# Four-layer hybrid of stick-breaking attention, convolution, gated linear attention and feed-forward blocks

A Trainium2 kernel in Tile, and a series of changes to it. Each change is traced through the code, then its result is given.

The kernel keeps the residual in two tiles `h[t]` of 128 rows and runs eight phases: a mixer and a feed-forward block for each of four layers. Weights stream in the order of `plan` through `nc.sync` into `raw`, are split by the Scalar and Vector engines into `hi` and `lo`, and enter TensorE as three float32r products that accumulate in the `acc` and `wk` tiles of PSUM. After each phase `finish` adds the normalised result to `h[t]` and, unless the phase is the last, normalises it again, transposes it and spreads it into `xth` and `xtl` for the next phase. Temporaries share the 20 places of `slots`, weights the rings of `RAW` and `RING` places. Dependences traced from reads and writes of tiles supply the semaphores, and `tc.issue_after` and the priorities shape the order of issue.

## The inputs

The reference program's inputs, by name, type and shape:

~~~text
x: float32 [1, 256, 1024]
norm_gains: float32 [4, 4, 1024]
sb_w_qkv: float32 [2, 1024, 3072]
sb_w_o: float32 [2, 1024, 1024]
conv_w_in: float32 [1, 1024, 3072]
conv_w: float32 [1, 3, 1024]
conv_w_out: float32 [1, 1024, 1024]
gla_w_in: float32 [1, 1024, 3088]
gla_w_gate_up: float32 [1, 16, 512]
gla_b_gate: float32 [1, 512]
gla_head_norm: float32 [1, 4, 256]
gla_w_o: float32 [1, 1024, 1024]
ffn_w_up: float32 [4, 1024, 4096]
ffn_w_down: float32 [4, 4096, 1024]
~~~

## The kernel

This version passes the check below.

~~~python
from contextlib import ExitStack
import numpy as np
import concourse.bass as bass
import concourse.tile as tile
from concourse import mybir
from concourse._compat import with_exitstack
F32 = mybir.dt.float32
F32R = mybir.dt.float32r
I32 = mybir.dt.int32
AF = mybir.ActivationFunctionType
ALU = mybir.AluOpType
PSUM = bass.MemoryType.PSUM
P = 128
D = 1024
UNIT = 1024
KT = D // P
SEQ = 256
NT = SEQ // P
DFF = 4096
DEPTH = 4
EPS = 1e-6
NEG = -1.0e30
LEVELS = [64, 32, 16, 8, 4, 2, 1]
HEADS = 4
NP = 8
C_ID, C_TRI, C_MSK, C_A = 0, 128, 256, 512
C_END = C_A + 16 * 128
M_LEV, M_DIAG, M_END = 0, 7 * 64, 7 * 64 + 128
def shape_constants():
    cf = np.zeros((P, C_END), np.float32)
    i = np.arange(P)
    cf[:, C_ID:C_ID + P] = np.eye(P)
    cf[:, C_TRI:C_TRI + P] = np.where(i[:, None] >= i[None, :], -1.0, 0.0)
    cf[:, C_MSK:C_MSK + P] = np.where(i[:, None] >= i[None, :], NEG, 0.0)
    cf[:, C_MSK + P:C_MSK + 2 * P] = cf[:, C_MSK:C_MSK + P]
    ci = np.zeros((P, M_END), np.int32)
    j, t = i[:, None], i[None, :]
    for n, s in enumerate(LEVELS):
        mid = (t // (2 * s)) * (2 * s) + s
        up = (t >= mid) & (j >= mid) & (j <= t)
        low = (t < mid) & (j > t) & (j < mid)
        for c in (C_A, C_A + 8 * P):
            cf[:, c + n * P:c + (n + 1) * P] = (up | low).astype(np.float32)
        uppers = i[(i // s) % 2 == 1]
        same = (i[:, None] // (2 * s)) == (uppers[None, :] // (2 * s))
        lower = ((i // s) % 2 == 0)[:, None]
        ci[:, M_LEV + n * 64:M_LEV + (n + 1) * 64] = (same & lower).astype(np.int32)
    cf[:, C_A + 7 * P:C_A + 8 * P] = (j > t).astype(np.float32)
    cf[:, C_A + 15 * P:C_A + 16 * P] = (j <= t).astype(np.float32)
    ci[:, M_DIAG:M_DIAG + P] = np.eye(P, dtype=np.int32)
    return cf, ci
@with_exitstack
def hybrid_kernel(ctx: ExitStack, tc: tile.TileContext, x, norm_gains, sb_w_qkv, sb_w_o,
                  conv_w_in, conv_w, conv_w_out, gla_w_in, gla_w_gate_up, gla_b_gate,
                  gla_head_norm, gla_w_o, ffn_w_up, ffn_w_down, const_f, const_i, out,
                  phases=None, LA=6, RAW=5, RING=9, SLOTS=20, HP=400, AP=200, EP=200, XP=-40, TP=(400, -80),
                  F1=5.9, F2=1.3, G0=2.0, G1=2.0, LAG=4, PS=2, STILL=15,
                  DEC=([(0, 0), (0, 1), (0, 2), (0, 3), (1, 3), (1, 0)], [(1, 1), (1, 2)])):
    nc = tc.nc
    all_phases = []
    for l in range(DEPTH):
        all_phases += [(("sb", "conv", "gla")[l % 3], l), ("ffn", l)]
    if phases is None:
        phases = all_phases
    def pool(name, bufs, **kw):
        return ctx.enter_context(tc.tile_pool(name=name, bufs=bufs, **kw))
    cp = pool("const", 1)
    rawp = pool("raw", RAW)
    hip = pool("hi", RING)
    lop = pool("lo", RING)
    slots = pool("slots", SLOTS)
    smp = pool("sm", 16)
    accp = pool("accp", 3, space=PSUM)
    wkp = pool("wkp", 2, space=PSUM)
    cnt = [0]
    def nm(s):
        cnt[0] += 1
        return f"{s}{cnt[0]}"
    def T(pl, shape, dt, tag):
        return pl.tile(shape, dt, tag=tag, name=nm(tag))
    def small(n=1):
        return T(smp, [P, 8], F32, "sm")[:, 0:n]
    def acc_tile():
        return T(accp, [P, 1024], F32, "acc")
    def wk_tile():
        return T(wkp, [P, 512], F32, "wk")
    def slot(shape=(P, 1024), dt=F32):
        return T(slots, list(shape), dt, "s")
    def scratch():
        return slot()
    def mm(o, l, r, start, stop):
        nc.tensor.matmul(out=o, lhsT=l, rhs=r, start=start, stop=stop, skip_group_check=True)
    nc.scalar.preload_act_table_set("natural_log_exp_and_others")
    h = []
    xv = x.rearrange("b (t p) d -> (b t) p d", p=P)
    for t in range(NT):
        ht = T(cp, [P, D], F32, f"h{t}")
        h.append(ht)
    for cs in (slice(0, 512), slice(512, D)):
        nc.sync.dma_start(out=h[0][:, cs], in_=xv[0][:, cs])
    cfl = T(cp, [P, C_A], F32, "cf")
    nc.scalar.dma_start(out=cfl[:, 0:P], in_=const_f[:, 0:P])
    ident = cfl[:, C_ID:C_ID + P]
    cr = T(cp, [P, C_A], F32R, "cr")
    ident_r, tri_r, msk_r = cr[:, C_ID:C_ID + P], cr[:, C_TRI:C_TRI + P], cr[:, C_MSK:C_MSK + 2 * P]
    mones = T(cp, [P, P], F32, "mones")
    nc.vector.memset(mones, -1.0)
    ones_r = T(cp, [P, P], F32R, "onesr")
    nc.vector.tensor_copy(out=ones_r, in_=mones)
    mhalf = T(cp, [P, 8], F32, "mhalf")
    nc.vector.memset(mhalf, -0.5)
    plan = []
    index = {}
    def add(key, w, k0, n, c0, b):
        a = UNIT // b
        for j in range(n // a):
            index[(key, j)] = len(plan)
            plan.append(((key, j), rows(w, k0 + j * a, a, c0, b), b))
    def rows(w, k0, n, c0, c):
        return w[k0 * P:(k0 + n) * P, c0:c0 + c].rearrange("(a p) c -> p a c", p=P)
    XG = 2
    for kind, l in phases:
        if kind == "ffn":
            for g in range(8):
                if g < XG:
                    if g == 0:
                        for j in range(4):
                            for gg in range(XG):
                                add((l, "up", gg, j), ffn_w_up[l], 2 * j, 2, 512 * gg, 512)
                else:
                    for k in range(2):
                        add((l, "up", g, k), ffn_w_up[l], 0, 8, 512 * g + 256 * k, 256)
                if g >= 2:
                    add((l, "dn", g - 2), ffn_w_down[l], 4 * (g - 2), 4, 0, 1024)
            for g in (6, 7):
                add((l, "dn", g), ffn_w_down[l], 4 * g, 4, 0, 1024)
        elif kind == "sb":
            w = sb_w_qkv[l // 3]
            add((l, "v"), w, 0, 8, 2048, 1024)
            for g in range(4):
                add((l, "q", g), w, 0, 8, 256 * g, 256)
                add((l, "k", g), w, 0, 8, 1024 + 256 * g, 256)
            add((l, "o"), sb_w_o[l // 3], 0, 8, 0, 1024)
        elif kind == "conv":
            w = conv_w_in[0]
            add((l, "b"), w, 0, 8, 0, 1024)
            for g in range(4):
                add((l, "c", g), w, 0, 8, 1024 + 256 * g, 256)
                add((l, "u", g), w, 0, 8, 2048 + 256 * g, 256)
            add((l, "o"), conv_w_out[0], 0, 8, 0, 1024)
        else:
            w = gla_w_in[0]
            add((l, "v"), w, 0, 8, 1024, 1024)
            for i in range(2):
                for g in range(2):
                    add((l, "qk"[i], g), w, 0, 8, 512 * i + 256 * g, 256)
            add((l, "g"), w, 0, 8, 2048, 1024)
            add((l, "o"), gla_w_o[0], 0, 8, 0, 1024)
    ready = {}
    emitted = [0]
    last = {}
    def emit_upto(n):
        while emitted[0] < min(n, len(plan)):
            key, view, b = plan[emitted[0]]
            raw = T(rawp, [P, UNIT], F32, "raw")
            last["weights"] = nc.sync.dma_start(out=raw.rearrange("p (a b) -> p a b", b=b), in_=view).ins
            hi = T(hip, [P, UNIT], F32R, "hi")
            lo = T(lop, [P, UNIT], F32R, "lo")
            for j in range(PS):
                cs = slice(j * UNIT // PS, (j + 1) * UNIT // PS)
                nc.scalar.copy(out=hi[:, cs], in_=raw[:, cs])
                nc.vector.tensor_tensor(out=lo[:, cs], in0=raw[:, cs], in1=hi[:, cs].bitcast(F32), op=ALU.subtract)
            ready[key] = (hi.rearrange("p (a b) -> p a b", b=b), lo.rearrange("p (a b) -> p a b", b=b))
            emitted[0] += 1
    def need(key, j=0):
        emit_upto(index[(key, j)] + 1 + LA)
        return ready[(key, j)]
    gains = {}
    def gain(l, i, eng=None):
        if (l, i) not in gains:
            gt = slot()
            (eng or nc.sync).dma_start(out=gt, in_=norm_gains[l:l + 1, i, :].broadcast_to([P, D]))
            gains[(l, i)] = gt
        return gains[(l, i)]
    def split(hi, lo, src):
        nc.scalar.copy(out=hi, in_=src)
        nc.vector.tensor_tensor(out=lo, in0=src, in1=hi.bitcast(F32), op=ALU.subtract)
    def rstd_of(ss, n=1, more=None):
        r = small(n)
        v = small(n)
        if more is None:
            nc.gpsimd.tensor_scalar(out=v, in0=ss, scalar1=EPS, scalar2=None, op0=ALU.add)
        else:
            nc.gpsimd.tensor_scalar(out=v, in0=ss, scalar1=more, scalar2=EPS, op0=ALU.add, op1=ALU.add)
        nc.gpsimd.tensor_tensor(out=r, in0=v, in1=mhalf[:, 0:n], op=ALU.pow)
        return r
    def sumsq(src):
        ss = small()
        nc.scalar.activation(out=scratch()[:, 0:src.shape[1]], in_=src, func=AF.Square, scale=1.0 / 32.0, accum_out=ss)
        return ss
    def add_norm(accs, l, i, t, dst=None):
        g = gain(l, i)
        ag = scratch()
        ss = []
        c = 0
        for a in accs:
            cs = slice(c, c + a.shape[1])
            c += a.shape[1]
            ss.append(sumsq(a))
            nc.vector.tensor_tensor(out=ag[:, cs], in0=a, in1=g[:, cs], op=ALU.mult)
        r = rstd_of(ss[0], 1, *ss[1:])
        for n, cs in enumerate([slice(0, D)] if dst is None else [slice(0, 512), slice(512, D)]):
            nc.vector.scalar_tensor_tensor(out=h[t][:, cs], in0=ag[:, cs], scalar=r, in1=h[t][:, cs], op0=ALU.mult, op1=ALU.add)
            if dst is not None:
                (nc.sync, nc.scalar)[n].dma_start(out=dst[:, cs], in_=h[t][:, cs])
    xth = T(cp, [P, KT, SEQ], F32R, "xth")
    xtl = T(cp, [P, KT, SEQ], F32R, "xtl")
    def transposes(src, dst, n):
        for j in range(n):
            nc.tensor.transpose(out=dst[:, j * P:(j + 1) * P], in_=src[:, j * P:(j + 1) * P], identity=ident)
    def pre_norm(l, i, t, first=False):
        g = gain(l, i)
        xn = scratch()
        if first:
            r = rstd_of(sumsq(h[t][:, 0:512]), 1, sumsq(h[t][:, 512:D]))
        else:
            ss = sumsq(h[t])
            nc.vector.tensor_tensor(out=xn, in0=h[t], in1=g, op=ALU.mult)
            r = rstd_of(ss)
        for half in range(2):
            cs = slice(half * 512, (half + 1) * 512)
            xh = xn[:, cs]
            if first:
                nc.vector.scalar_tensor_tensor(out=xh, in0=h[t][:, cs], scalar=r, in1=g[:, cs], op0=ALU.mult, op1=ALU.mult)
            else:
                nc.vector.tensor_scalar(out=xh, in0=xh, scalar1=r, scalar2=None, op0=ALU.mult)
        return xn
    def turned(xn, t):
        ws = [wk_tile() for _ in range(2)]
        for half, w in enumerate(ws):
            transposes(xn[:, half * 512:], w, 4)
        return ws
    def spread(ws, t):
        for half, w in enumerate(ws):
            wv = w.rearrange("p (a b) -> p a b", b=P)
            sl = (slice(None), slice(4 * half, 4 * half + 4), slice(t * P, (t + 1) * P))
            split(xth[sl], xtl[sl], wv)
    def banks(acc):
        return [acc[:, 0:512], acc[:, 512:1024]]
    def x_stat(acc, lh, ll, units, first, last):
        for _ in x_stat_steps(acc, lh, ll, units, first, last):
            pass
    def x_stat_steps(acc, lh, ll, units, first, last):
        nk = len(units)
        for k, ws in enumerate(units):
            st, sp = first and k == 0, last and k == nk - 1
            for n, (wh, wl) in enumerate(ws):
                mm(acc[n], lh[k], wh, st, False)
            for n, (wh, wl) in enumerate(ws):
                mm(acc[n], lh[k], wl, False, False)
            for n, (wh, wl) in enumerate(ws):
                mm(acc[n], ll[k], wh, False, sp)
            yield 0.65 * len(ws)
    def xs(t):
        ts = slice(t * P, (t + 1) * P)
        return [xth[:, k, ts] for k in range(KT)], [xtl[:, k, ts] for k in range(KT)]
    def wide(key, j):
        hi, lo = need(key, j)
        return [(hi[:, 0, n * 512:(n + 1) * 512], lo[:, 0, n * 512:(n + 1) * 512]) for n in range(2)]
    def x_proj_steps(acc, t, key):
        lh, ll = xs(t)
        for j in range(KT):
            yield from x_stat_steps(banks(acc), lh[j:], ll[j:], [wide(key, j)], j == 0, j == KT - 1)
    def x_proj(t, key):
        acc = acc_tile()
        for _ in x_proj_steps(acc, t, key):
            pass
        return acc
    def w_stat_steps(o, key):
        for k in range(KT):
            hi, lo = need(key, k // 4)
            for j in range(2):
                cs = slice(j * P, (j + 1) * P)
                oj = o[:, j * SEQ:(j + 1) * SEQ]
                mm(oj, hi[:, k % 4, cs], xth[:, k, :], k == 0 and j == 0, False)
                mm(oj, hi[:, k % 4, cs], xtl[:, k, :], False, False)
                mm(oj, lo[:, k % 4, cs], xth[:, k, :], False, k == KT - 1)
            yield 0.65
    def w_stat(o, key):
        for _ in w_stat_steps(o, key):
            pass
    class Fill:
        def __init__(self, *gens):
            self.gens = list(gens)
        def __call__(self, us=None):
            while self.gens and (us is None or us > 0.15):
                try:
                    us_ = next(self.gens[0])
                    if us is not None:
                        us -= us_
                except StopIteration:
                    self.gens.pop(0)
    def u_pair():
        return slot((P, 4, SEQ), F32R), slot((P, 4, SEQ), F32R)
    def out_proj_steps(l, us, finish):
        for t in range(NT):
            acc = acc_tile()
            ts = slice(t * P, (t + 1) * P)
            for j in range(KT):
                yield from x_stat_steps(banks(acc), [us[j // 4][0][:, j % 4, ts]], [us[j // 4][1][:, j % 4, ts]],
                                        [wide((l, "o"), j)], j == 0, j == KT - 1)
            finish([acc], t)
    def out_proj(l, us, finish):
        Fill(out_proj_steps(l, us, finish))()
    def ffn(l, finish, final=False):
        us = {}
        accs = [None, None]
        parts = {}
        def up_x():
            prs = [u_pair() for _ in range(XG)]
            for g in range(XG):
                us[g] = prs[g]
            for t in range(NT):
                acc = acc_tile()
                lh, ll = xs(t)
                for k in range(4):
                    un = [need((l, "up", g, k)) for g in range(XG)]
                    ws = [[(hi[:, a, :], lo[:, a, :]) for hi, lo in un] for a in range(2)]
                    x_stat(banks(acc), lh[2 * k:], ll[2 * k:], ws, k == 0, k == 3)
                r = scratch()
                nc.scalar.activation(out=r, in_=acc, func=AF.Relu)
                s = scratch()
                nc.vector.tensor_tensor(out=s, in0=r, in1=r, op=ALU.mult)
                for g in range(XG):
                    w = wk_tile()
                    transposes(s[:, g * 512:], w, 4)
                    sl = (slice(None), slice(0, 4), slice(t * P, (t + 1) * P))
                    split(us[g][0][sl], us[g][1][sl], w.rearrange("p (a b) -> p a b", b=P))
        def up_w(g):
            us[g] = u_pair()
            for k in range(2):
                w = wk_tile()
                w_stat(w, (l, "up", g, k))
                rs = scratch()
                r, s = rs[:, 0:512], rs[:, 512:1024]
                nc.scalar.activation(out=r, in_=w, func=AF.Relu)
                nc.vector.tensor_tensor(out=s, in0=r, in1=r, op=ALU.mult)
                hi = us[g][0][:, 2 * k:2 * k + 2, :].rearrange("p a b -> p (a b)")
                lo = us[g][1][:, 2 * k:2 * k + 2, :].rearrange("p a b -> p (a b)")
                nc.scalar.activation(out=hi, in_=r, func=AF.Square)
                nc.vector.tensor_tensor(out=lo, in0=s, in1=hi.bitcast(F32), op=ALU.subtract)
        def down(g, ts_):
            for k in range(4):
                for t in ts_:
                    if accs[t] is None:
                        accs[t] = acc_tile()
                        parts[t] = banks(accs[t])
                        if final and t == NT - 1:
                            parts[t][1] = acc_tile()[:, 0:512]
                    sl = slice(t * P, (t + 1) * P)
                    x_stat(parts[t], [us[g][0][:, k, sl]], [us[g][1][:, k, sl]], [wide((l, "dn", g), k)],
                           g == 0 and k == 0, g == 7 and k == 3)
        up_x()
        for g in range(XG, 8):
            up_w(g)
            if g >= 2:
                down(g - 2, (0, 1))
        for t in range(NT):
            if final and t == NT - 1:
                for n in range(2):
                    for g in (6, 7):
                        for k in range(4):
                            sl = slice(t * P, (t + 1) * P)
                            x_stat(parts[t][n:], [us[g][0][:, k, sl]], [us[g][1][:, k, sl]],
                                   [wide((l, "dn", g), k)[n:n + 1]], False, g == 7 and k == 3)
            else:
                down(6, (t,))
                down(7, (t,))
            finish(parts[t] if final and t == NT - 1 else [accs[t]], t)
    def padded():
        qpad = []
        for i in range(4):
            q = slot((P, 2, 2, SEQ), F32R)
            nc.gpsimd.memset(q.bitcast(F32), 0.0)
            qpad.append(q)
        return qpad
    def sb(l, finish):
        qpad = early.pop() if early else padded()
        vs = []
        if l == 0:
            accs = [acc_tile() for _ in range(NT)]
            gens = [x_proj_steps(accs[t], t, (l, "v")) for t in range(NT)]
            for j in range(KT + LAG):
                for t in range(NT):
                    if 0 <= j - LAG * t < KT:
                        next(gens[t])
        for t in range(NT):
            acc = accs[t] if l == 0 else x_proj(t, (l, "v"))
            v = slot()
            if t == 0:
                nc.vector.tensor_copy(out=v, in_=acc)
            else:
                nc.scalar.copy(out=v, in_=acc)
            vs.append(v)
        us = [u_pair(), u_pair()]
        def qk_steps(g, res):
            w = wk_tile()
            yield from w_stat_steps(w, (l, "q", g))
            qs = []
            wv = w.rearrange("p (a b) -> p a b", b=SEQ)
            with tc.high_priority(offset=EP):
                for j in range(2):
                    q = qpad[(2 * g + j) % 4]
                    for hd in range(2):
                        rs = slice(64 * hd, 64 * hd + 64)
                        nc.scalar.activation(out=q[rs, 0, hd, :], in_=wv[rs, j, :], func=AF.Copy, scale=0.125)
                        nc.vector.scalar_tensor_tensor(out=q[rs, 1, hd, :], in0=wv[rs, j, :], scalar=0.125,
                                                       in1=q[rs, 0, hd, :].bitcast(F32), op0=ALU.mult, op1=ALU.subtract)
                    qs.append(q)
            w = wk_tile()
            yield from w_stat_steps(w, (l, "k", g))
            k = slot((P, 2, 512), F32R)
            with tc.high_priority(offset=EP):
                split(k[:, 0, :], k[:, 1, :], w)
            res[g] = (qs, k)
        def logits(pairs):
            res = []
            for q, k in pairs:
                z = acc_tile()
                z0, z1 = z[:, 0:512], z[:, 512:768]
                z0v = z0.rearrange("p (a b) -> p a b", b=SEQ)
                mm(z0v[:, :, 0:P], ident_r, msk_r.rearrange("p (a b) -> p a b", b=P), True, False)
                mm(z1, ident_r, msk_r, True, False)
                for a, b in ((0, 0), (0, 1), (1, 0)):
                    mm(z0, k[:, a, 0:P], q[:, b, :, :].rearrange("p a b -> p (a b)"), False, False)
                for a, b in ((0, 0), (0, 1), (1, 0)):
                    mm(z1, k[:, a, P:2 * P], q[:, b, :, P:2 * P], False, False)
                res.append((z, scratch()[:, 0:768], scratch()[:, 0:768], slot((P, 768), F32R), slot((P, 768), F32R)))
            for z, a, sp, sh, sl in res:
                nc.scalar.activation(out=a, in_=z[:, 0:768], func=AF.Abs)
            for z, a, sp, sh, sl in res:
                nc.scalar.activation(out=a, in_=a, func=AF.Exp, scale=-1.0)
            for z, a, sp, sh, sl in res:
                nc.scalar.activation(out=a, in_=a, func=AF.Ln, bias=1.0)
                nc.vector.scalar_tensor_tensor(out=sp, in0=z[:, 0:768], scalar=0.0, in1=a, op0=ALU.max, op1=ALU.add)
            for z, a, sp, sh, sl in res:
                nc.scalar.copy(out=sh, in_=sp)
                nc.vector.tensor_tensor(out=sl, in0=sp, in1=sh.bitcast(F32), op=ALU.subtract)
            return [(z, sh, sl) for z, a, sp, sh, sl in res]
        def suffix(zs):
            wts = []
            for z, sh, sl in zs:
                z0, z1 = z[:, 0:512], z[:, 512:768]
                z0v = z0.rearrange("p (a b) -> p a b", b=SEQ)
                for n, s in enumerate((sh, sl)):
                    s1 = s[:, 512:768]
                    mm(z1, tri_r, s1, False, n == 1)
                    mm(z0, tri_r, s[:, 0:512], False, False)
                    mm(z0v[:, :, P:2 * P], ones_r, s1.rearrange("p (a b) -> p a b", b=P), False, n == 1)
                wt = scratch()[:, 0:768]
                nc.scalar.activation(out=wt, in_=z[:, 0:768], func=AF.Exp)
                wts.append((z, wt))
            return wts
        def mixed(pr, zw):
            z, wt = zw
            o = z[:, 768:1024]
            for hd in range(2):
                rows_ = slice(64 * hd, 64 * hd + 64)
                vc = slice(pr * P + 64 * hd, pr * P + 64 * hd + 64)
                mm(o[rows_, 0:SEQ], vs[0][:, vc], wt[:, hd * SEQ:(hd + 1) * SEQ], True, False)
                mm(o[rows_, P:SEQ], vs[1][:, vc], wt[:, 512 + hd * P:512 + (hd + 1) * P], False, True)
            split(us[pr // 4][0][:, pr % 4, :], us[pr // 4][1][:, pr % 4, :], o)
        rest_of_constants()
        qkv = {}
        Fill(qk_steps(0, qkv))()
        proj = out_proj_steps(l, us, finish)
        for g in range(4):
            qs, k = qkv[g]
            fill = Fill(qk_steps(g + 1, qkv)) if g < 3 else Fill(proj)
            with tc.high_priority(offset=AP):
                zs = logits([(qs[0], k[:, :, 0:SEQ]), (qs[1], k[:, :, SEQ:512])])
            fill(F1)
            with tc.high_priority(offset=XP):
                ws = suffix(zs)
            fill(F2)
            with tc.high_priority(offset=AP):
                mixed(2 * g, ws[0])
            fill(None if g < 3 else 0)
            with tc.high_priority(offset=AP):
                mixed(2 * g + 1, ws[1])
        fill()
    def conv(l, finish):
        cw = T(cp, [P, 3, KT], F32, "cw")
        with tc.issue_after(last["weights"]):
            nc.sync.dma_start(out=cw, in_=conv_w[0].rearrange("i (k p) -> p i k", p=P))
        bt = [slot((P, 4, SEQ)) for _ in range(2)]
        bs = []
        for t in range(NT):
            acc = x_proj(t, (l, "b"))
            b = scratch()
            nc.scalar.copy(out=b, in_=acc)
            bs.append(b)
        def turn(t):
            for half in range(2):
                w = wk_tile()
                transposes(bs[t][:, half * 512:], w, 4)
                nc.vector.tensor_copy(out=bt[half][:, :, t * P:(t + 1) * P], in_=w.rearrange("p (a b) -> p a b", b=P))
        turn(0)
        us = [u_pair(), u_pair()]
        for g in range(4):
            w = wk_tile()
            w_stat(w, (l, "c", g))
            cs = scratch()
            c, y = cs[:, 0:512], cs[:, 512:1024]
            nc.scalar.copy(out=c, in_=w)
            if g == 0:
                turn(1)
            w = wk_tile()
            w_stat(w, (l, "u", g))
            hp = slot((P, 2, SEQ + 2))
            nc.gpsimd.memset(hp[:, :, 0:2], 0.0)
            nc.vector.tensor_tensor(out=hp[:, :, 2:SEQ + 2], in0=w.rearrange("p (a b) -> p a b", b=SEQ),
                                    in1=c.rearrange("p (a b) -> p a b", b=SEQ), op=ALU.mult)
            for j in range(2):
                f = 2 * g + j
                yj = y[:, j * SEQ:(j + 1) * SEQ]
                nc.scalar.activation(out=yj, in_=hp[:, j, 0:SEQ], func=AF.Copy, scale=cw[:, 0, f:f + 1])
                for i in (1, 2):
                    nc.vector.scalar_tensor_tensor(out=yj, in0=hp[:, j, i:i + SEQ], scalar=cw[:, i, f:f + 1],
                                                   in1=yj, op0=ALU.mult, op1=ALU.add)
            btv = bt[g // 2][:, 2 * (g % 2):2 * (g % 2) + 2, :].rearrange("p a b -> p (a b)")
            yb = scratch()[:, 0:512]
            nc.vector.tensor_tensor(out=yb, in0=y, in1=btv, op=ALU.mult)
            sl = (slice(None), slice(2 * (g % 2), 2 * (g % 2) + 2), slice(None))
            split(us[g // 2][0][sl].rearrange("p a b -> p (a b)"), us[g // 2][1][sl].rearrange("p a b -> p (a b)"), yb)
        out_proj(l, us, finish)
    def gla(l, finish):
        dma = nc.sync.dma_start
        wg = slot((P, 512))
        nc.gpsimd.memset(wg, 0.0)
        dma(out=wg[0:16, :], in_=gla_w_gate_up[0])
        dma(out=wg[32:33, :], in_=gla_b_gate)
        alr = slot((P, KT, 16))
        dma(out=alr, in_=rows(gla_w_in[0], 0, 8, 3072, 16))
        alw = [slot((P, KT, P), F32R) for _ in range(2)]
        for a in alw:
            nc.gpsimd.memset(a.bitcast(F32), 0.0)
        split(alw[0][:, :, 0:16], alw[1][:, :, 0:16], alr)
        amats = []
        for t in range(NT):
            st = slot((P, 8 * P))
            dma(out=st, in_=const_f[:, C_A + 8 * P * t:C_A + 8 * P * (t + 1)])
            am = slot((P, 8 * P), F32R)
            nc.vector.tensor_copy(out=am, in_=st)
            amats.append(am.rearrange("p (a b) -> p a b", b=P))
        vs = []
        for t in range(NT):
            acc = x_proj(t, (l, "v"))
            v = slot()
            nc.scalar.copy(out=v, in_=acc)
            vs.append(v)
        w = wk_tile()
        for k in range(KT):
            mm(w[:, 0:SEQ], alw[0][:, k, :], xth[:, k, :], k == 0, False)
            mm(w[:, 0:SEQ], alw[0][:, k, :], xtl[:, k, :], False, False)
            mm(w[:, 0:SEQ], alw[1][:, k, :], xth[:, k, :], False, k == KT - 1)
        alT = slot((P, SEQ))
        with tc.high_priority(offset=AP):
            nc.scalar.copy(out=alT, in_=w[:, 0:SEQ])
            nc.gpsimd.memset(alT[32:33, :], 1.0)
        qk4 = [slot((P, HEADS, SEQ)) for _ in range(2)]
        def qk_unit(i, g):
            w = wk_tile()
            yield from w_stat_steps(w, (l, ("q", "k")[i], g))
            o = qk4[i][:, 2 * g:2 * g + 2, :].rearrange("p a b -> p (a b)")
            if i == 0:
                nc.scalar.activation(out=o, in_=w, func=AF.Copy, scale=float(P) ** -0.5)
            else:
                nc.vector.tensor_copy(out=o, in_=w)
        Fill(qk_unit(0, 0))()
        ghl = [slot((P, NT, 512), F32R) for _ in range(2)]
        with tc.high_priority(offset=AP):
            w = acc_tile()
            for t in range(NT):
                mm(w[:, t * 512:(t + 1) * 512], alT[:, t * P:(t + 1) * P], wg, True, True)
            a, lg = scratch(), scratch()
            nc.scalar.activation(out=a, in_=w, func=AF.Abs)
            nc.scalar.activation(out=a, in_=a, func=AF.Exp, scale=-1.0)
            nc.scalar.activation(out=a, in_=a, func=AF.Ln, bias=1.0)
            nc.vector.scalar_tensor_tensor(out=lg, in0=w, scalar=0.0, in1=a, op0=ALU.min, op1=ALU.subtract)
            split(*(g.rearrange("p a b -> p (a b)") for g in ghl), lg)
        es = {}
        def decays(t, pr):
            acc = acc_tile()
            av = acc.rearrange("p (h l b) -> p h l b", h=HEADS, l=2)
            for hd in range(HEADS):
                for n in range(2):
                    mm(av[:, hd, :, :], ghl[n][:, t, hd * P:(hd + 1) * P], amats[t][:, 2 * pr:2 * pr + 2, :], n == 0, n == 1)
            e = slot()
            nc.scalar.activation(out=e, in_=acc, func=AF.Exp, scale=1.0 / 16.0)
            es[(t, pr)] = e.rearrange("p (h l b) -> p h l b", h=HEADS, l=2)
        fill = Fill(qk_unit(0, 1), qk_unit(1, 0), qk_unit(1, 1))
        fill(5.2)
        for t, pr in DEC[0]:
            decays(t, pr)
            fill(1.4)
        fill()
        cif = slot((P, M_END), I32)
        dma(out=cif, in_=const_i)
        hn = slot()
        dma(out=hn, in_=gla_head_norm.rearrange("a h d -> a (h d)").broadcast_to([P, D]))
        q4, k4 = qk4
        def diagonal(t):
            ts = slice(t * P, (t + 1) * P)
            pt = slot((P, HEADS, P))
            nc.gpsimd.memset(pt, 0.0)
            w = wk_tile()
            for hd in range(HEADS):
                mm(w[:, hd * P:(hd + 1) * P], k4[:, hd, ts], q4[:, hd, ts], True, True)
            dm = cif[:, M_DIAG:M_DIAG + P].rearrange("p (a b) -> p a b", a=1).broadcast_to([P, HEADS, P])
            nc.vector.copy_predicated(out=pt, mask=dm, data=w.rearrange("p (a b) -> p a b", b=P))
            return pt
        def weigh(t, pr):
            ts = slice(t * P, (t + 1) * P)
            ev = es[(t, pr)]
            for lv in range(2):
                n = 2 * pr + lv
                e = ev[:, :, lv, :]
                if n == 7:
                    nc.vector.tensor_tensor(out=e, in0=e, in1=(k4, q4)[t][:, :, ts], op=ALU.mult)
                else:
                    s = LEVELS[n]
                    for half, src in ((0, k4), (1, q4)):
                        def vw(ap):
                            return ap.rearrange("p h (b x s) -> p h b x s", x=2, s=s)[:, :, :, half, :]
                        nc.vector.tensor_tensor(out=vw(e), in0=vw(e), in1=vw(src[:, :, ts]), op=ALU.mult)
        def level_scores(t, pr, pt):
            ev = es[(t, pr)]
            sw = wk_tile()
            for lv in range(2):
                n = 2 * pr + lv
                if n == 7:
                    continue
                s = LEVELS[n]
                so = sw[:, lv * 256:(lv + 1) * 256].rearrange("p (h c) -> p h c", h=HEADS)
                for hd in range(HEADS):
                    mu = ev[:, hd, lv, :].rearrange("p (b x s) -> p b x s", x=2, s=s)[:, :, 1, :]
                    mm(so[:, hd, :], ev[:, hd, lv, :], mu, True, True)
                po = pt.rearrange("p h (b x s) -> p h b x s", x=2, s=s)[:, :, :, 1, :]
                ms = cif[:, M_LEV + 64 * n:M_LEV + 64 * (n + 1)].rearrange("p (a b s) -> p a b s", a=1, s=s)
                ms = ms.broadcast_to([P, HEADS, 64 // s, s])
                nc.vector.copy_predicated(out=po, mask=ms, data=so.rearrange("p h (b s) -> p h b s", s=s))
        def gate_steps(t, res):
            acc = acc_tile()
            yield from x_proj_steps(acc, t, (l, "g"))
            a = scratch()
            nc.scalar.activation(out=a, in_=acc, func=AF.Abs)
            nc.scalar.activation(out=a, in_=a, func=AF.Exp, scale=-1.0)
            nc.scalar.activation(out=a, in_=a, func=AF.Ln, bias=1.0)
            nc.vector.scalar_tensor_tensor(out=a, in0=acc, scalar=0.0, in1=a, op0=ALU.min, op1=ALU.subtract)
            nc.scalar.activation(out=a, in_=a, func=AF.Exp)
            gg = slot()
            nc.vector.tensor_tensor(out=gg, in0=acc, in1=a, op=ALU.mult)
            nc.gpsimd.tensor_tensor(out=gg, in0=gg, in1=hn, op=ALU.mult)
            res[t] = gg
        def mix(t, parts, gg, us):
            acc = acc_tile()
            for hd in range(HEADS):
                o = acc[:, hd * 256:(hd + 1) * 256]
                for n, (pt, v) in enumerate(parts):
                    mm(o, pt[:, hd, :], v[:, hd * 256:(hd + 1) * 256], n == 0, n == len(parts) - 1)
            ss = small(HEADS)
            jk = scratch()
            for hd in range(HEADS):
                cs = slice(hd * 256, (hd + 1) * 256)
                nc.scalar.activation(out=jk[:, cs], in_=acc[:, cs], func=AF.Square, scale=1.0 / 16.0, accum_out=ss[:, hd:hd + 1])
            og = scratch()
            nc.vector.tensor_tensor(out=og, in0=acc, in1=gg, op=ALU.mult)
            r = rstd_of(ss, HEADS)
            for half in range(2):
                for hd in (2 * half, 2 * half + 1):
                    cs = slice(hd * 256, (hd + 1) * 256)
                    nc.vector.tensor_scalar(out=og[:, cs], in0=og[:, cs], scalar1=r[:, hd:hd + 1], scalar2=None, op0=ALU.mult)
                w = wk_tile()
                transposes(og[:, half * 512:], w, 4)
                sl = (slice(None), slice(0, 4), slice(t * P, (t + 1) * P))
                split(us[half][0][sl], us[half][1][sl], w.rearrange("p (a b) -> p a b", b=P))
        gates = {}
        fill = Fill(gate_steps(0, gates))
        for pr in range(4):
            weigh(0, pr)
        p0 = diagonal(0)
        fill(G0)
        for pr in range(4):
            with tc.high_priority(offset=AP):
                level_scores(0, pr, p0)
            fill(G0)
            if pr < len(DEC[1]):
                decays(*DEC[1][pr])
        fill()
        fill = Fill(gate_steps(1, gates))
        for pr in (3, 0, 1, 2):
            weigh(1, pr)
        us = [u_pair(), u_pair()]
        p1 = diagonal(1)
        fill(G1)
        with tc.high_priority(offset=AP):
            mix(0, [(p0, vs[0])], gates[0], us)
        w = wk_tile()
        for hd in range(HEADS):
            mm(w[:, hd * P:(hd + 1) * P], es[(0, 3)][:, hd, 1, :], es[(1, 3)][:, hd, 1, :], True, True)
        px = slot((P, HEADS, P))
        nc.scalar.copy(out=px.rearrange("p a b -> p (a b)"), in_=w)
        for pr in (3, 0, 1, 2):
            with tc.high_priority(offset=AP):
                level_scores(1, pr, p1)
            fill(G1)
        fill()
        with tc.high_priority(offset=AP):
            mix(1, [(px, vs[0]), (p1, vs[1])], gates[1], us)
        out_proj(l, us, finish)
    pre = {"ffn": 2}
    k, l = phases[0]
    gain(l, pre.get(k, 0), nc.scalar)
    still = slot((P, 512), F32R)
    nc.vector.memset(still.bitcast(F32), 0.0)
    w = wk_tile()
    for n in range(STILL):
        mm(w, ones_r, still, True, True)
    early = [padded()]
    with tc.manual_schedule(engines={mybir.EngineType.DVE, mybir.EngineType.Activation}):
        first = (l, pre.get(k, 0))
        ws = turned(pre_norm(*first, 0, True), 0)
        emit_upto(1)
        spread(ws, 0)
        nc.sync.dma_start(out=h[1], in_=xv[1])
        ws = turned(pre_norm(*first, 1), 1)
        emit_upto(2)
        spread(ws, 1)
        emit_upto(3)
        emit_upto(LA)
    rest = [True]
    def rest_of_constants():
        if rest:
            rest.pop()
            with tc.issue_after(last["weights"]):
                nc.sync.dma_start(out=cfl[:, P:C_A], in_=const_f[:, P:C_A])
            nc.vector.tensor_copy(out=cr, in_=cfl)
    outv = out.rearrange("b (t p) d -> (b t) p d", p=P)
    for n, (kind, l) in enumerate(phases):
        nxt = phases[n + 1] if n + 1 < len(phases) else None
        def finish(acc, t, kind=kind, l=l, nxt=nxt):
            with tc.high_priority(offset=HP):
                add_norm(acc, l, 3 if kind == "ffn" else 1, t, None if nxt else outv[t])
                if nxt:
                    xn = pre_norm(nxt[1], pre.get(nxt[0], 0), t)
            if nxt:
                with tc.high_priority(offset=TP[t]):
                    ws = turned(xn, t)
                with tc.high_priority(offset=HP):
                    spread(ws, t)
        if kind == "ffn":
            ffn(l, finish, nxt is None)
        else:
            {"sb": sb, "conv": conv, "gla": gla}[kind](l, finish)
_INS = ["x", "norm_gains", "sb_w_qkv", "sb_w_o", "conv_w_in", "conv_w", "conv_w_out", "gla_w_in",
        "gla_w_gate_up", "gla_b_gate", "gla_head_norm", "gla_w_o", "ffn_w_up", "ffn_w_down"]
_OUTS = [((1, 256, 1024), "float32")]
def kernel(**inputs):
    import concourse.bacc as _bacc
    from concourse.bass_utils import run_bass_kernel_spmd as _run
    nc = _bacc.Bacc("TRN2", target_bir_lowering=False, num_devices=1)
    inputs = dict(inputs)
    inputs["const_f"], inputs["const_i"] = shape_constants()
    arrays, args = {}, []
    for name in _INS + ["const_f", "const_i"]:
        a = np.ascontiguousarray(inputs[name])
        arrays[f"in_{name}_dram"] = a
        args.append(nc.dram_tensor(f"in_{name}_dram", a.shape, mybir.dt.from_np(a.dtype), kind="ExternalInput").ap())
    for i, (shape, dtype) in enumerate(_OUTS):
        dt = mybir.dt.from_np(np.dtype(dtype))
        args.append(nc.dram_tensor(f"out_{i}_dram", shape, dt, kind="ExternalOutput").ap())
    with tile.TileContext(nc) as tc:
        hybrid_kernel(tc, *args)
    r = _run(nc, [arrays], core_ids=[0])
    got = tuple(r.results[0][f"out_{i}_dram"] for i in range(len(_OUTS)))
    return got[0]
~~~

## The check

Each version is built for the chip and then run in the instruction-level simulator with its race detector on. The run must end, and the outputs must be finite and agree with the reference within bounds. A version can fail by a data race (a PSUM bank conflict among them), a semaphore race, a deadlock, NaN or inf, wrong values, a read of memory that it has not written, or a refusal by the build. The simulator fills memory that was never written with NaN and refuses most reads of bytes that still belong to an earlier tile. Tile gives a tile its slot at its first write; tiles of one tag take their slots in the order in which the code first writes them, while other ready work may be reordered; a deadlock over slots is found when the kernel is built.

## Change 1, to the kernel above

~~~diff
--- before.py
+++ after.py
@@ -54,7 +54,7 @@
                   conv_w_in, conv_w, conv_w_out, gla_w_in, gla_w_gate_up, gla_b_gate,
                   gla_head_norm, gla_w_o, ffn_w_up, ffn_w_down, const_f, const_i, out,
                   phases=None, LA=6, RAW=5, RING=9, SLOTS=20, HP=400, AP=200, EP=200, XP=-40, TP=(400, -80),
-                  F1=5.9, F2=1.3, G0=2.0, G1=2.0, LAG=4, PS=2, STILL=15,
+                  F1=5.9, F2=1.3, G0=2.0, G1=2.0, LAG=1, PS=2,
                   DEC=([(0, 0), (0, 1), (0, 2), (0, 3), (1, 3), (1, 0)], [(1, 1), (1, 2)])):
     nc = tc.nc
     all_phases = []
@@ -158,12 +158,11 @@
             add((l, "o"), gla_w_o[0], 0, 8, 0, 1024)
     ready = {}
     emitted = [0]
-    last = {}
     def emit_upto(n):
         while emitted[0] < min(n, len(plan)):
             key, view, b = plan[emitted[0]]
             raw = T(rawp, [P, UNIT], F32, "raw")
-            last["weights"] = nc.sync.dma_start(out=raw.rearrange("p (a b) -> p a b", b=b), in_=view).ins
+            nc.sync.dma_start(out=raw.rearrange("p (a b) -> p a b", b=b), in_=view)
             hi = T(hip, [P, UNIT], F32R, "hi")
             lo = T(lop, [P, UNIT], F32R, "lo")
             for j in range(PS):
@@ -377,15 +376,12 @@
                 down(6, (t,))
                 down(7, (t,))
             finish(parts[t] if final and t == NT - 1 else [accs[t]], t)
-    def padded():
+    def sb(l, finish):
         qpad = []
         for i in range(4):
             q = slot((P, 2, 2, SEQ), F32R)
             nc.gpsimd.memset(q.bitcast(F32), 0.0)
             qpad.append(q)
-        return qpad
-    def sb(l, finish):
-        qpad = early.pop() if early else padded()
         vs = []
         if l == 0:
             accs = [acc_tile() for _ in range(NT)]
@@ -491,8 +487,7 @@
         fill()
     def conv(l, finish):
         cw = T(cp, [P, 3, KT], F32, "cw")
-        with tc.issue_after(last["weights"]):
-            nc.sync.dma_start(out=cw, in_=conv_w[0].rearrange("i (k p) -> p i k", p=P))
+        nc.gpsimd.dma_start(out=cw, in_=conv_w[0].rearrange("i (k p) -> p i k", p=P))
         bt = [slot((P, 4, SEQ)) for _ in range(2)]
         bs = []
         for t in range(NT):
@@ -721,13 +716,7 @@
         out_proj(l, us, finish)
     pre = {"ffn": 2}
     k, l = phases[0]
-    gain(l, pre.get(k, 0), nc.scalar)
-    still = slot((P, 512), F32R)
-    nc.vector.memset(still.bitcast(F32), 0.0)
-    w = wk_tile()
-    for n in range(STILL):
-        mm(w, ones_r, still, True, True)
-    early = [padded()]
+    gain(l, pre.get(k, 0), nc.sync)
     with tc.manual_schedule(engines={mybir.EngineType.DVE, mybir.EngineType.Activation}):
         first = (l, pre.get(k, 0))
         ws = turned(pre_norm(*first, 0, True), 0)
@@ -743,8 +732,7 @@
     def rest_of_constants():
         if rest:
             rest.pop()
-            with tc.issue_after(last["weights"]):
-                nc.sync.dma_start(out=cfl[:, P:C_A], in_=const_f[:, P:C_A])
+            nc.gpsimd.dma_start(out=cfl[:, P:C_A], in_=const_f[:, P:C_A])
             nc.vector.tensor_copy(out=cr, in_=cfl)
     outv = out.rearrange("b (t p) d -> (b t) p d", p=P)
     for n, (kind, l) in enumerate(phases):
~~~

The change drops the `still` matmuls, lowers `LAG` to 1, zeroes `qpad` inside `sb`, loads the first gain through `nc.sync`, and loads `cw` and the rest of `cfl` from `nc.gpsimd` without `tc.issue_after`. Two things are to be checked: whether the first writes of the `slots` tiles, `qpad` included, can proceed in code order, and whether `cr` and `cw` are read only after their loads land.

`sb` takes four `slot((P, 2, 2, SEQ), F32R)` tiles, each first written by `nc.gpsimd.memset(q.bitcast(F32), 0.0)`, which stands in the code after the opening block's last read of its gain and its `xn` tiles. Even if none of them were released early, `logits` for `g` = 3 would hold 4 `qpad`, 2 `vs`, 4 tiles in `us`, 1 `k`, and `a`, `sp`, `sh`, `sl` for two pairs, so no more than 4 + 2 + 4 + 1 + 8 = 19 of `SLOTS=20`, and in code order no other point of `sb` holds more than that. Each first write finds a place once the lines above it have run. With `LAG=1` the loop makes 9 trips; `gens[0]` steps at `j` 0 to 7 and `gens[1]` at 1 to 8, eight steps each.

`cfl` gets columns 0 to 127 through `nc.scalar` and 128 to 511 through `nc.gpsimd`. `nc.vector.tensor_copy(out=cr, in_=cfl)` reads all 512, so it waits for both loads, and `logits` and `suffix` read `cr` behind that copy. `cw` is written by its load alone; `scale=cw[:, 0, f:f + 1]` and `scalar=cw[:, i, f:f + 1]` read those bytes later in the code, which makes a tracked wait. Both places hold.

Verdict: it passes the check.

Result: the version passed the check.

## Change 2, to the kernel above

~~~diff
--- before.py
+++ after.py
@@ -192,7 +192,7 @@
             nc.gpsimd.tensor_scalar(out=v, in0=ss, scalar1=EPS, scalar2=None, op0=ALU.add)
         else:
             nc.gpsimd.tensor_scalar(out=v, in0=ss, scalar1=more, scalar2=EPS, op0=ALU.add, op1=ALU.add)
-        nc.gpsimd.tensor_tensor(out=r, in0=v, in1=mhalf[:, 0:n], op=ALU.pow)
+        last["pow"] = nc.gpsimd.tensor_tensor(out=r, in0=v, in1=mhalf[:, 0:n], op=ALU.pow).ins
         return r
     def sumsq(src):
         ss = small()
@@ -377,15 +377,13 @@
                 down(6, (t,))
                 down(7, (t,))
             finish(parts[t] if final and t == NT - 1 else [accs[t]], t)
-    def padded():
+    def sb(l, finish):
         qpad = []
         for i in range(4):
             q = slot((P, 2, 2, SEQ), F32R)
-            nc.gpsimd.memset(q.bitcast(F32), 0.0)
+            with tc.issue_after(last["pow"]):
+                nc.gpsimd.memset(q.bitcast(F32), 0.0)
             qpad.append(q)
-        return qpad
-    def sb(l, finish):
-        qpad = early.pop() if early else padded()
         vs = []
         if l == 0:
             accs = [acc_tile() for _ in range(NT)]
@@ -721,13 +719,7 @@
         out_proj(l, us, finish)
     pre = {"ffn": 2}
     k, l = phases[0]
-    gain(l, pre.get(k, 0), nc.scalar)
-    still = slot((P, 512), F32R)
-    nc.vector.memset(still.bitcast(F32), 0.0)
-    w = wk_tile()
-    for n in range(STILL):
-        mm(w, ones_r, still, True, True)
-    early = [padded()]
+    gain(l, pre.get(k, 0), nc.sync)
     with tc.manual_schedule(engines={mybir.EngineType.DVE, mybir.EngineType.Activation}):
         first = (l, pre.get(k, 0))
         ws = turned(pre_norm(*first, 0, True), 0)
~~~

The change removes the `still` matmuls and the early padding, loads the first gain through `nc.sync`, and zeroes `qpad` in `sb` under `tc.issue_after(last["pow"])`. Two things are to be checked: whether the edge from `last["pow"]` to each memset forms no cycle with the order of first writes in `slots`, and whether each `qpad` tile is zeroed before `qk_steps` writes its halves.

`last["pow"]` is the newest `op=ALU.pow` on `nc.gpsimd`, the engine of the memsets, so each memset is ordered after it. When `sb(0)` is traced it comes from `pre_norm(*first, 1)`; when `sb(3)` is traced, from the `pre_norm` in the last `finish` of the feed-forward block before it. That instruction reads `v` from `smp` and `mhalf` from `cp`; behind it stand a `sumsq` and its `scratch()`, whose first write precedes `qpad` in the code. The four `qpad` places wait only on tiles whose readers also come earlier. The new edge and the slot order both run from earlier lines to later ones, so no circle closes.

Each memset covers a whole tile, 2 × 2 × 256 elements on 128 partitions. In `qk_steps` the Scalar engine writes `q[rs, 0, hd, :]` and the Vector engine `q[rs, 1, hd, :]`, inside those bytes and later in the code, so both wait for the memset. `qpad[(2 * g + j) % 4]` uses each tile in two groups with the same `rs` and `hd`, so the other halves stay zero for `logits`.

Verdict: it passes the check.

Result: the version passed the check.

## Change 3, on top of change 2

~~~diff
--- before.py
+++ after.py
@@ -719,7 +719,12 @@
         out_proj(l, us, finish)
     pre = {"ffn": 2}
     k, l = phases[0]
-    gain(l, pre.get(k, 0), nc.sync)
+    gain(l, pre.get(k, 0), nc.scalar)
+    still = slot((P, 512), F32R)
+    nc.vector.memset(still.bitcast(F32), 0.0)
+    w = wk_tile()
+    for n in range(STILL):
+        mm(w, ones_r, still, True, True)
     with tc.manual_schedule(engines={mybir.EngineType.DVE, mybir.EngineType.Activation}):
         first = (l, pre.get(k, 0))
         ws = turned(pre_norm(*first, 0, True), 0)
@@ -735,8 +740,7 @@
     def rest_of_constants():
         if rest:
             rest.pop()
-            with tc.issue_after(last["weights"]):
-                nc.sync.dma_start(out=cfl[:, P:C_A], in_=const_f[:, P:C_A])
+            nc.gpsimd.dma_start(out=cfl[:, P:C_A], in_=const_f[:, P:C_A])
             nc.vector.tensor_copy(out=cr, in_=cfl)
     outv = out.rearrange("b (t p) d -> (b t) p d", p=P)
     for n, (kind, l) in enumerate(phases):
~~~

The change restores the `still` tile with its `STILL` matmuls, loads the first gain through `nc.scalar`, and loads the rest of `cfl` from `nc.gpsimd` without `tc.issue_after`. Two things are to be checked: whether the copy into `cr` waits for that load of `cfl[:, P:C_A]`, and whether `still` and its `wk` tile are released so that later tiles of `slots` and `wkp` get their places.

`rest_of_constants` runs its body once, since `rest.pop()` empties `rest`. The load writes columns 128 to 511 of `cfl`; columns 0 to 127 came through `nc.scalar`. `nc.vector.tensor_copy(out=cr, in_=cfl)` reads all 512 columns, so it depends on both transfers whichever queue issued them. `ident_r`, `tri_r` and `msk_r` are views of `cr`, and their matmuls in `logits` and `suffix` depend on the copy. Without `tc.issue_after` the load may start early, yet its 384 columns have no earlier reader or writer, so an early start harms nothing.

`still` is written by one `nc.vector.memset` and read by `STILL=15` matmuls, which need only it and `ones_r`. Those 15 are also the only accesses of the `wk` tile `w`. After the fifteenth, `still` returns its place among the 20 of `slots`, and `w` its place among the 2 of `wkp`. The first `turned` takes two `wk` tiles: one finds the free place, the other waits for `w`, whose matmuls wait for nothing in `turned`. Both tiles are released.

Verdict: it passes the check.

Result: the version passed the check.

## Change 4, on top of change 1

~~~diff
--- before.py
+++ after.py
@@ -53,7 +53,7 @@
 def hybrid_kernel(ctx: ExitStack, tc: tile.TileContext, x, norm_gains, sb_w_qkv, sb_w_o,
                   conv_w_in, conv_w, conv_w_out, gla_w_in, gla_w_gate_up, gla_b_gate,
                   gla_head_norm, gla_w_o, ffn_w_up, ffn_w_down, const_f, const_i, out,
-                  phases=None, LA=6, RAW=5, RING=9, SLOTS=20, HP=400, AP=200, EP=200, XP=-40, TP=(400, -80),
+                  phases=None, LA=6, RAW=5, RING=9, SLOTS=20, HP=400, AP=200, EP=200, XP=-40, TURN=(6, 7),
                   F1=5.9, F2=1.3, G0=2.0, G1=2.0, LAG=1, PS=2,
                   DEC=([(0, 0), (0, 1), (0, 2), (0, 3), (1, 3), (1, 0)], [(1, 1), (1, 2)])):
     nc = tc.nc
@@ -212,8 +212,8 @@
             nc.vector.scalar_tensor_tensor(out=h[t][:, cs], in0=ag[:, cs], scalar=r, in1=h[t][:, cs], op0=ALU.mult, op1=ALU.add)
             if dst is not None:
                 (nc.sync, nc.scalar)[n].dma_start(out=dst[:, cs], in_=h[t][:, cs])
-    xth = T(cp, [P, KT, SEQ], F32R, "xth")
-    xtl = T(cp, [P, KT, SEQ], F32R, "xtl")
+    xt = T(cp, [P, KT, 2, SEQ], F32R, "xt")
+    xth, xtl = xt[:, :, 0, :], xt[:, :, 1, :]
     def transposes(src, dst, n):
         for j in range(n):
             nc.tensor.transpose(out=dst[:, j * P:(j + 1) * P], in_=src[:, j * P:(j + 1) * P], identity=ident)
@@ -244,6 +244,13 @@
             wv = w.rearrange("p (a b) -> p a b", b=P)
             sl = (slice(None), slice(4 * half, 4 * half + 4), slice(t * P, (t + 1) * P))
             split(xth[sl], xtl[sl], wv)
+    pending = []
+    def turn_pending():
+        while pending:
+            xn, t = pending.pop()
+            ws = turned(xn, t)
+            with tc.high_priority(offset=HP):
+                spread(ws, t)
     def banks(acc):
         return [acc[:, 0:512], acc[:, 512:1024]]
     def x_stat(acc, lh, ll, units, first, last):
@@ -269,6 +276,8 @@
     def x_proj_steps(acc, t, key):
         lh, ll = xs(t)
         for j in range(KT):
+            if j == TURN[1]:
+                turn_pending()
             yield from x_stat_steps(banks(acc), lh[j:], ll[j:], [wide(key, j)], j == 0, j == KT - 1)
     def x_proj(t, key):
         acc = acc_tile()
@@ -288,6 +297,26 @@
     def w_stat(o, key):
         for _ in w_stat_steps(o, key):
             pass
+    def w_wide(key, two):
+        if two:
+            parts = [wk_tile().rearrange("p (j b) -> p j b", j=1) for _ in range(2)]
+            o = [p[:, 0, :] for p in parts]
+        else:
+            parts = [acc_tile().rearrange("p (j b) -> p j b", j=2)]
+            o = [parts[0][:, j, :] for j in range(2)]
+        for k in range(KT):
+            hi, lo = need(key, k // 4)
+            for j in range(2):
+                cs = slice(j * P, (j + 1) * P)
+                mm(o[j], hi[:, k % 4, cs], xt[:, k, :, :].rearrange("p c s -> p (c s)"), k == 0, False)
+                mm(o[j][:, SEQ:2 * SEQ], lo[:, k % 4, cs], xth[:, k, :], False, k == KT - 1)
+        return parts
+    def w_sum(parts, out, small_out):
+        n = 2 // len(parts)
+        for j, part in enumerate(parts):
+            js = slice(j * n, (j + 1) * n)
+            nc.scalar.copy(out=small_out[:, js, :], in_=part[:, :, SEQ:2 * SEQ])
+            nc.vector.tensor_tensor(out=out[:, js, :], in0=part[:, :, 0:SEQ], in1=small_out[:, js, :], op=ALU.add)
     class Fill:
         def __init__(self, *gens):
             self.gens = list(gens)
@@ -355,7 +384,7 @@
                         accs[t] = acc_tile()
                         parts[t] = banks(accs[t])
                         if final and t == NT - 1:
-                            parts[t][1] = acc_tile()[:, 0:512]
+                            parts[t][1] = wk_tile()
                     sl = slice(t * P, (t + 1) * P)
                     x_stat(parts[t], [us[g][0][:, k, sl]], [us[g][1][:, k, sl]], [wide((l, "dn", g), k)],
                            g == 0 and k == 0, g == 7 and k == 3)
@@ -377,11 +406,14 @@
                 down(7, (t,))
             finish(parts[t] if final and t == NT - 1 else [accs[t]], t)
     def sb(l, finish):
+        def padded(eng):
+            for i in range(4):
+                q = slot((P, 2, 2, SEQ), F32R)
+                eng.memset(q.bitcast(F32), 0.0)
+                qpad.append(q)
         qpad = []
-        for i in range(4):
-            q = slot((P, 2, 2, SEQ), F32R)
-            nc.gpsimd.memset(q.bitcast(F32), 0.0)
-            qpad.append(q)
+        if l == 0:
+            padded(nc.gpsimd)
         vs = []
         if l == 0:
             accs = [acc_tile() for _ in range(NT)]
@@ -398,6 +430,8 @@
             else:
                 nc.scalar.copy(out=v, in_=acc)
             vs.append(v)
+            if l and t == 0:
+                padded(nc.vector)
         us = [u_pair(), u_pair()]
         def qk_steps(g, res):
             w = wk_tile()
@@ -503,19 +537,18 @@
         turn(0)
         us = [u_pair(), u_pair()]
         for g in range(4):
-            w = wk_tile()
-            w_stat(w, (l, "c", g))
             cs = scratch()
             c, y = cs[:, 0:512], cs[:, 512:1024]
-            nc.scalar.copy(out=c, in_=w)
+            halves = lambda ap: ap.rearrange("p (a b) -> p a b", b=SEQ)
+            w_sum(w_wide((l, "c", g), False), halves(c), halves(y))
             if g == 0:
                 turn(1)
-            w = wk_tile()
-            w_stat(w, (l, "u", g))
+            ub = scratch()
+            u = halves(ub[:, 0:512])
+            w_sum(w_wide((l, "u", g), False), u, halves(ub[:, 512:1024]))
             hp = slot((P, 2, SEQ + 2))
             nc.gpsimd.memset(hp[:, :, 0:2], 0.0)
-            nc.vector.tensor_tensor(out=hp[:, :, 2:SEQ + 2], in0=w.rearrange("p (a b) -> p a b", b=SEQ),
-                                    in1=c.rearrange("p (a b) -> p a b", b=SEQ), op=ALU.mult)
+            nc.vector.tensor_tensor(out=hp[:, :, 2:SEQ + 2], in0=u, in1=halves(c), op=ALU.mult)
             for j in range(2):
                 f = 2 * g + j
                 yj = y[:, j * SEQ:(j + 1) * SEQ]
@@ -743,10 +776,7 @@
                 if nxt:
                     xn = pre_norm(nxt[1], pre.get(nxt[0], 0), t)
             if nxt:
-                with tc.high_priority(offset=TP[t]):
-                    ws = turned(xn, t)
-                with tc.high_priority(offset=HP):
-                    spread(ws, t)
+                pending.append((xn, t))
         if kind == "ffn":
             ffn(l, finish, nxt is None)
         else:
~~~

The change merges `xth` and `xtl` into `xt`, defers turning and spreading to `turn_pending`, gives `conv` the wide products `w_wide` and `w_sum`, and moves some padding and accumulators. Two things are to be checked: whether `turn_pending` has spread each phase's rows before `up_x`, `x_proj_steps` or any other reader uses them, and whether the two halves of each `w_wide` output accumulate every product exactly once.

`finish` now ends with `pending.append((xn, t))`, and `turn_pending()` is called at one line, in `x_proj_steps` under `if j == TURN[1]:`, that is at `j` = 7. `sb(0)` leaves two entries in `pending`. `ffn(0)` then runs `up_x`, which takes `lh, ll = xs(t)` straight into `x_stat`, and `up_w`, whose `w_stat` reads `xth` and `xtl`. Neither passes through `x_proj_steps`, so all these reads are traced before any new `spread` and see the rows the opening block put there for `sb(0)`.

The feed-forward block's own `finish` raises `pending` to four. In `conv`, steps `j` 0 to 6 for `t` = 0 use the old rows too; at `j` = 7 `pending.pop()` takes the newest first, so the two entries left by `sb(0)` are spread last and overwrite the convolution's rows.

In `w_wide` columns 0 to 255 of each `o[j]` sum `hi` times `xth`; columns 256 to 511 sum `hi` times `xtl` and `lo` times `xth`, each once, and `w_sum` adds the halves. That place holds, but both row blocks of `h` receive products of the wrong inputs, and `out` carries wrong values.

Verdict: it gives wrong values.

Result: the version gave wrong values.

~~~text
output 0 (1, 256, 1024): relative error 8.567e-01 (under 2e-2 is asked for); farthest at (0, 9, 127): -5.135831832885742 for 6.610597610473633
~~~

## Change 5, on top of change 3

~~~diff
--- before.py
+++ after.py
@@ -740,7 +740,8 @@
     def rest_of_constants():
         if rest:
             rest.pop()
-            nc.gpsimd.dma_start(out=cfl[:, P:C_A], in_=const_f[:, P:C_A])
+            with tc.issue_after(last["weights"]):
+                nc.sync.dma_start(out=cfl[:, P:C_A], in_=const_f[:, P:C_A])
             nc.vector.tensor_copy(out=cr, in_=cfl)
     outv = out.rearrange("b (t p) d -> (b t) p d", p=P)
     for n, (kind, l) in enumerate(phases):
~~~

The change moves the load of `cfl[:, P:C_A]` from `nc.gpsimd` back to `nc.sync`, under `tc.issue_after(last["weights"])`. Two things are to be checked: whether the edge from `last["weights"]` leaves the load able to issue without a cycle through the `raw`, `hi` and `lo` slots, and whether the copy into `cr` waits for the load before `logits` and `suffix` use it.

When `rest_of_constants()` is traced in `sb(0)`, the last new weights came from `need` for the eighth `"v"` unit, index 7, which ran `emit_upto(7 + 1 + 6)`. So `last["weights"]` is the load of unit 13, on `nc.sync` like the `cfl` load. With `RAW=5`, its `raw` tile needs unit 8's place, free once unit 8 is split. Units 0 to 8 fill exactly the nine places of `hi` and of `lo` (`RING=9`), so those splits need no matmul to release anything. Unit 13 therefore issues without `cr`, and the `cfl` load after it; the edge closes no circle.

The edge orders issue only. What guards `cr` is the data: `nc.vector.tensor_copy(out=cr, in_=cfl)` reads all 512 columns, 384 of them written by this load, so it waits for the load's own completion. `ident_r`, `tri_r` and `msk_r` lie in `cr`; their first reader is `mm(z0v[:, :, 0:P], ident_r, ...)` in `logits`, later in the code than the copy, and `suffix` follows it. Each of these matmuls depends on the copy, so both places hold.

Verdict: it passes the check.

Result: the version passed the check.
